# Rebalancing of the early top-k selection rounds across score tiles on the Vector engine

A Trainium2 kernel in raw Bass, reviewed for correctness before it was run.

## The reference

~~~python
import math
import jax, jax.numpy as jnp
from jax import lax
import numpy as np
D_MODEL = 1024
BATCH = 1
SEQ = 1024
DEPTH = 1
DEC_BATCH = 1
DEC_SEQ = 64
PAST_LEN = 512
CHUNK = 64
Q_BLOCK = 128
D_LRU = 1024
N_LRU_HEADS = 8
LRU_HEAD = D_LRU // N_LRU_HEADS
CONV_W = 4
LRU_C = 8.0
N_HEADS = 8
N_KV_HEADS = 2
HEAD_DIM = 128
GROUP = N_HEADS // N_KV_HEADS
D_ATT = N_HEADS * HEAD_DIM
KV_DIM = N_KV_HEADS * HEAD_DIM
N_IDX_HEADS = 8
IDX_DIM = 64
TOPK_MAX = 256
D_MIX = D_LRU + D_ATT
IN_SPLITS = (D_LRU, D_LRU, D_ATT, KV_DIM, KV_DIM, D_ATT, N_IDX_HEADS * IDX_DIM, IDX_DIM, N_IDX_HEADS)
IN_OFFSETS = (1024, 2048, 3072, 3328, 3584, 4608, 5120, 5184)
D_IN = 5192
EPS = 1e-6
kernel_name = "hybrid_rglru_dsa_stream_step"
def rms_norm(x, g):
    xf = x.astype(jnp.float32)
    y = xf * lax.rsqrt(jnp.mean(xf * xf, axis=-1, keepdims=True) + EPS)
    return (y * g.astype(jnp.float32)).astype(x.dtype)
def causal_conv(u, buf, w, b):
    T = u.shape[1]
    up = jnp.concatenate([buf.astype(u.dtype), u], axis=1)
    y = b
    for j in range(CONV_W):
        y = y + up[:, j:j + T] * w[j]
    return y, up[:, -(CONV_W - 1):]
def _lru_combine(left, right):
    a1, b1 = left
    a2, b2 = right
    return a1 * a2, a2 * b1 + b2
def rg_lru(u, h0, w_r, b_r, w_i, b_i, lam, reset_first):
    B, T, _ = u.shape
    uf = u.astype(jnp.float32)
    uh = uf.reshape(B, T, N_LRU_HEADS, LRU_HEAD)
    r = jax.nn.sigmoid(jnp.einsum('bthi,hij->bthj', uh, w_r.astype(jnp.float32)) + b_r.astype(jnp.float32)).reshape(B, T, D_LRU)
    gi = jax.nn.sigmoid(jnp.einsum('bthi,hij->bthj', uh, w_i.astype(jnp.float32)) + b_i.astype(jnp.float32)).reshape(B, T, D_LRU)
    log_a = -LRU_C * r * jax.nn.softplus(-lam.astype(jnp.float32))
    a = jnp.exp(log_a)
    mult = jnp.sqrt(-jnp.expm1(2.0 * log_a))
    if reset_first:
        mult = mult.at[:, 0].set(1.0)
    bterm = mult * gi * uf
    a_cum, b_cum = lax.associative_scan(_lru_combine, (a, bterm), axis=1)
    h = b_cum + a_cum * h0.astype(jnp.float32)[:, None]
    return h, h[:, -1]
def dsa_block(q, iq, iw, q_pos, k_all, v_all, ik_all, topk):
    B, Tq = q.shape[0], q.shape[1]
    L = k_all.shape[1]
    neg = jnp.finfo(jnp.float32).min
    key_pos = jnp.arange(L)
    adm = (key_pos[None, :] // CHUNK) <= (q_pos[:, None] // CHUNK)
    s = jnp.einsum('bthd,bsd->bths', iq.astype(jnp.float32), ik_all.astype(jnp.float32))
    score = jnp.einsum('bths,bth->bts', jax.nn.relu(s), iw.astype(jnp.float32))
    score = jnp.where(adm[None], score, neg)
    _, idx = lax.top_k(score, topk)
    valid = (idx // CHUNK) <= (q_pos[None, :, None] // CHUNK)
    kg = jax.vmap(lambda kk, ii: kk[ii])(k_all, idx)
    vg = jax.vmap(lambda vv, ii: vv[ii])(v_all, idx)
    qg = q.reshape(B, Tq, N_KV_HEADS, GROUP, HEAD_DIM).astype(jnp.float32)
    logits = jnp.einsum('bthgd,btkhd->bthgk', qg, kg.astype(jnp.float32)) * (HEAD_DIM ** -0.5)
    logits = jnp.where(valid[:, :, None, None, :], logits, neg)
    p = jax.nn.softmax(logits, axis=-1)
    o = jnp.einsum('bthgk,btkhd->bthgd', p, vg.astype(jnp.float32))
    return o.reshape(B, Tq, D_ATT)
def layer(x, c, conv_buf, h0, k_past, v_past, ik_past, pos0, reset_first,
          w_mod, b_mod, g_norm, w_in, conv_w, conv_b, w_r, b_r, w_i, b_i,
          lru_lambda, g_a, g_b, w_out):
    B, T, _ = x.shape
    dt = x.dtype
    mod = jax.nn.silu(c) @ w_mod + b_mod
    shift, scale, gate = jnp.split(mod, 3, axis=-1)
    hn = rms_norm(x, g_norm) * (1.0 + scale[:, None]) + shift[:, None]
    u = hn @ w_in
    xa, za, q, k, v, zb, iq, ik, iw = jnp.split(u, IN_OFFSETS, axis=-1)
    xa_c, conv_new = causal_conv(xa, conv_buf, conv_w, conv_b)
    h, h_last = rg_lru(xa_c, h0, w_r, b_r, w_i, b_i, lru_lambda, reset_first)
    ya = rms_norm(h.astype(dt), g_a) * jax.nn.silu(za)
    q = q.reshape(B, T, N_HEADS, HEAD_DIM)
    k = k.reshape(B, T, N_KV_HEADS, HEAD_DIM)
    v = v.reshape(B, T, N_KV_HEADS, HEAD_DIM)
    iq = iq.reshape(B, T, N_IDX_HEADS, IDX_DIM)
    iw = iw * ((N_IDX_HEADS * IDX_DIM) ** -0.5)
    k_all = jnp.concatenate([k_past.astype(dt), k], axis=1)
    v_all = jnp.concatenate([v_past.astype(dt), v], axis=1)
    ik_all = jnp.concatenate([ik_past.astype(dt), ik], axis=1)
    L = k_all.shape[1]
    topk = min(TOPK_MAX, L // 4)
    q_pos = pos0 + jnp.arange(T)
    if T >= Q_BLOCK and T % Q_BLOCK == 0:
        nblk = T // Q_BLOCK
        def to_blocks(a):
            return jnp.moveaxis(a.reshape((B, nblk, Q_BLOCK) + a.shape[2:]), 1, 0)
        ob = lax.map(lambda a: dsa_block(a[0], a[1], a[2], a[3], k_all, v_all, ik_all, topk),
                     (to_blocks(q), to_blocks(iq), to_blocks(iw), q_pos.reshape(nblk, Q_BLOCK)))
        ob = jnp.moveaxis(ob, 0, 1).reshape(B, T, D_ATT)
    else:
        ob = dsa_block(q, iq, iw, q_pos, k_all, v_all, ik_all, topk)
    yb = rms_norm(ob.astype(dt), g_b) * jax.nn.silu(zb)
    y = jnp.concatenate([ya, yb], axis=-1) @ w_out
    x_out = x + gate[:, None] * y
    return x_out, k, v, ik, h_last.astype(dt), conv_new
def setup_inputs(seed: int = 0) -> dict:
    key = jax.random.key(seed)
    ks = jax.random.split(key, 24)
    f32 = jnp.float32
    nrm = lambda k, s, sc: jax.random.normal(k, s, f32) * sc
    u = jax.random.uniform(ks[20], (DEPTH, D_LRU), f32, 0.9, 0.999)
    p = u ** (1.0 / LRU_C)
    lru_lambda = jnp.log(p) - jnp.log1p(-p)
    return {
        "x_prompt": nrm(ks[0], (BATCH, SEQ, D_MODEL), 1.0),
        "x_sample": nrm(ks[1], (DEC_BATCH, DEC_SEQ, D_MODEL), 1.0),
        "c_prompt": nrm(ks[2], (BATCH, D_MODEL), 1.0),
        "c_sample": nrm(ks[3], (DEC_BATCH, D_MODEL), 1.0),
        "cache_k": nrm(ks[4], (DEPTH, DEC_BATCH, PAST_LEN, N_KV_HEADS, HEAD_DIM), 1.0),
        "cache_v": nrm(ks[5], (DEPTH, DEC_BATCH, PAST_LEN, N_KV_HEADS, HEAD_DIM), 1.0),
        "cache_idx_k": nrm(ks[6], (DEPTH, DEC_BATCH, PAST_LEN, IDX_DIM), 1.0),
        "state_lru_h": nrm(ks[7], (DEPTH, DEC_BATCH, D_LRU), 0.5),
        "state_conv": nrm(ks[8], (DEPTH, DEC_BATCH, CONV_W - 1, D_LRU), 1.0),
        "w_mod": nrm(ks[9], (DEPTH, D_MODEL, 3 * D_MODEL), 0.5 * D_MODEL ** -0.5),
        "b_mod": nrm(ks[10], (DEPTH, 3 * D_MODEL), 0.02),
        "g_norm": 1.0 + nrm(ks[11], (DEPTH, D_MODEL), 0.02),
        "w_in": nrm(ks[12], (DEPTH, D_MODEL, D_IN), D_MODEL ** -0.5),
        "conv_w": nrm(ks[13], (DEPTH, CONV_W, D_LRU), CONV_W ** -0.5),
        "conv_b": nrm(ks[14], (DEPTH, D_LRU), 0.02),
        "w_r": nrm(ks[15], (DEPTH, N_LRU_HEADS, LRU_HEAD, LRU_HEAD), LRU_HEAD ** -0.5),
        "b_r": nrm(ks[16], (DEPTH, N_LRU_HEADS, LRU_HEAD), 0.02),
        "w_i": nrm(ks[17], (DEPTH, N_LRU_HEADS, LRU_HEAD, LRU_HEAD), LRU_HEAD ** -0.5),
        "b_i": nrm(ks[18], (DEPTH, N_LRU_HEADS, LRU_HEAD), 0.02),
        "lru_lambda": lru_lambda,
        "g_a": 1.0 + nrm(ks[19], (DEPTH, D_LRU), 0.02),
        "g_b": 1.0 + nrm(ks[21], (DEPTH, D_ATT), 0.02),
        "w_out": nrm(ks[22], (DEPTH, D_MIX, D_MODEL), D_MIX ** -0.5),
        "g_final": 1.0 + nrm(ks[23], (D_MODEL,), 0.02),
    }
def reference(x_prompt, x_sample, c_prompt, c_sample, cache_k, cache_v, cache_idx_k,
              state_lru_h, state_conv, w_mod, b_mod, g_norm, w_in, conv_w, conv_b,
              w_r, b_r, w_i, b_i, lru_lambda, g_a, g_b, w_out, g_final):
    dt = x_prompt.dtype
    Bp = x_prompt.shape[0]
    past_len = cache_k.shape[2]
    xp, xs = x_prompt, x_sample
    kp_l, vp_l, ikp_l, hp_l, cp_l = [], [], [], [], []
    ks_l, vs_l, iks_l, hs_l, cs_l = [], [], [], [], []
    for l in range(DEPTH):
        w = (w_mod[l], b_mod[l], g_norm[l], w_in[l], conv_w[l], conv_b[l], w_r[l], b_r[l],
             w_i[l], b_i[l], lru_lambda[l], g_a[l], g_b[l], w_out[l])
        xp, kp, vp, ikp, hp, cp = layer(
            xp, c_prompt,
            jnp.zeros((Bp, CONV_W - 1, D_LRU), dt), jnp.zeros((Bp, D_LRU), dt),
            jnp.zeros((Bp, 0, N_KV_HEADS, HEAD_DIM), dt), jnp.zeros((Bp, 0, N_KV_HEADS, HEAD_DIM), dt),
            jnp.zeros((Bp, 0, IDX_DIM), dt), 0, True, *w)
        xs, ks_, vs, iks, hs, cs = layer(
            xs, c_sample, state_conv[l], state_lru_h[l], cache_k[l], cache_v[l], cache_idx_k[l],
            past_len, False, *w)
        kp_l.append(kp); vp_l.append(vp); ikp_l.append(ikp); hp_l.append(hp); cp_l.append(cp)
        ks_l.append(ks_); vs_l.append(vs); iks_l.append(iks); hs_l.append(hs); cs_l.append(cs)
    y_prompt = rms_norm(xp, g_final)
    y_sample = rms_norm(xs, g_final)
    return (y_prompt, y_sample,
            jnp.stack(kp_l), jnp.stack(vp_l), jnp.stack(ikp_l), jnp.stack(hp_l), jnp.stack(cp_l),
            jnp.stack(ks_l), jnp.stack(vs_l), jnp.stack(iks_l), jnp.stack(hs_l), jnp.stack(cs_l))
_drawn_inputs = setup_inputs
def setup_inputs(seed=0):
    import zlib
    import numpy as np
    out = dict(_drawn_inputs(seed))
    spreads = {}
    factors = {'g_norm': 2.771, 'b_r': 8.0, 'b_i': 7.042, 'g_a': 8.0, 'g_b': 8.0, 'g_final': 2.902}
    for name, (base, spread) in spreads.items():
        noise = np.random.default_rng([zlib.crc32(name.encode()), seed]).standard_normal(out[name].shape)
        drawn = base * np.exp(spread * noise) if base else spread * noise
        out[name] = __import__('jax').numpy.asarray(drawn.astype(out[name].dtype))
    for name, factor in factors.items():
        out[name] = (out[name] * factor).astype(out[name].dtype)
    return out
~~~

## The kernel before

This version passed the check below.

Parts that the change does not touch are left out, as marked.

~~~python
import concourse.bass as bass
import concourse.mybir as mybir
import numpy as np
from concourse.alu_op_type import AluOpType as ALU
F32 = mybir.dt.float32
F32R = mybir.dt.float32r
BF16 = mybir.dt.bfloat16
ACT = mybir.ActivationFunctionType
AX = mybir.AxisListType
P = 128
D = 1024
KT = D // P
T_PROMPT = 1024
T_SAMPLE = 64
S0 = T_PROMPT + 4
TP = S0 + T_SAMPLE
NCH = 3
CH = TP // NCH
CHUNK = 64
PAST = 512
NKEY = T_PROMPT + PAST + T_SAMPLE
NH, NKV, GROUP = 8, 2, 4
IDX = 64
TOPK_P, TOPK_S = 256, 144
EPS = 1e-6
NEG = -3.4028234663852886e38
TAKEN = -3.0e38
BIAS = -1.0e30
SM_SCALE = P ** -0.5
IW_SCALE = (NH * IDX) ** -0.5
NT = 9
ROUND_ONE_TILES = (7, 6, 5, 4, 3, 2)
XA, ZA, QQ, KK, VV, ZB, IQ, IK = 0, 1024, 2048, 3072, 3328, 3584, 4608, 5120
V_SHIFT, V_SCALE, V_GATE, V_GN, V_CW, V_CB, V_LAM, V_BR, V_BI, V_GA, V_GB, V_H0, V_SC, V_DECAY, NVEC = (
    0, 8, 16, 24, 32, 64, 72, 80, 88, 96, 104, 112, 120, 144, 160)
J_IQ, J_Q, J_K, J_V, J_LRU, J_ZB, J_END = 1, 5, 13, 15, 17, 33, 41
S_LRU, S_ZB = 17, 49
SETS_PER_STEP = 4
def tile_at(i):
    return (i * P, P) if i < NT - 1 else (S0, T_SAMPLE)
def keys_of(i):
    return (0, P * (i + 1)) if i < NT - 1 else (T_PROMPT, PAST + T_SAMPLE)
def pieces_of(i):
    n = keys_of(i)[1]
    if n <= 512:
        return [(0, n)]
    return [(0, n // 2), (n // 2, n - n // 2)]
def score_at(i):
    if i == NT - 1:
        return sum(P * (t + 1) for t in range(2, 8))
    return sum(P * (t + 1) for t in range(2, i))
def bias_at(i):
    return sum(P * (t + 1) for t in range(min(i, NT - 1)))
SCORES = score_at(NT - 1) + PAST + T_SAMPLE
BIASES = bias_at(NT - 1) + PAST + T_SAMPLE
INDEX_TILES = (7, 6, 5, 4, 3, 2, 8)
POOL_TILES = (3, 8)
def index_units():
    parts = [[(i, h, p) for i in INDEX_TILES if (i in POOL_TILES) == pool for h in range(NH)
              for p in range(len(pieces_of(i)))] for pool in (False, True)]
    spread = [((n + 0.5) / len(part), unit) for part in parts for n, unit in enumerate(part)]
    return [unit for _, unit in sorted(spread)]
INDEX_UNITS = index_units()
def units_before(u):
    pool = INDEX_UNITS[u][0] in POOL_TILES
    return sum((i in POOL_TILES) == pool for i, _, _ in INDEX_UNITS[:u])
POOL_UNITS = sum(i in POOL_TILES for i, _, _ in INDEX_UNITS)
DVE_UNITS = len(INDEX_UNITS) - POOL_UNITS
Q_INSIDE = 2
Q_STEPS = [(b, c, k) for b in range(Q_INSIDE) for c in range(NCH) for k in range(KT)]
def q_step_after(u):
    return Q_STEPS[u // 2] if u % 2 and u // 2 < len(Q_STEPS) else None
PASSES = [(i, g) for i in (2, 8, 3, 4, 5, 6, 7, 1, 0) for g in range(NKV)]
SMALL_PASS = PASSES.index((1, 0))
def key_tiles(i):
    k0, n = keys_of(i)
    return [(k0 + P * t, min(P, n - P * t)) for t in range((n + P - 1) // P)]
OUT_ORDER = [(0, 0), (1, 0), (2, 0), (3, 0), (0, 1), (1, 1)]
for _t in range(4, NT):
    OUT_ORDER += [(_t, 0), (_t - 2, 1)]
OUT_ORDER += [(NT - 2, 1), (NT - 1, 1)]
WO_PASS = 4
INSIDE = 2
FILL_AFTER = {SMALL_PASS: 1, SMALL_PASS + 1: 2, SMALL_PASS + 2: 2, SMALL_PASS + 3: 4}
FILL_BEFORE = {SMALL_PASS + 1: 1, SMALL_PASS + 2: 3}
def attention_order():
    steps = [("head", u) for u in range(GROUP)] + [("turn", 0)]
    x = fills = 0
    def fill(n):
        nonlocal fills
        for _ in range(min(n, INSIDE * KT - fills)):
            steps.append(("fill", fills))
            fills += 1
            if fills % KT == 0:
                steps.append(("take", fills // KT - 1))
                steps.append(("prep", INSIDE + fills // KT - 1))
    for a, (i, g) in enumerate(PASSES):
        kts = len(key_tiles(i))
        more = a + 1 < len(PASSES)
        heads = [("head", u) for u in range(GROUP * (a + 1), GROUP * (a + 2))] if more else []
        at_once = -(-GROUP // max(1, kts - 2))
        for t in range(kts):
            last = t == kts - 1
            if last:
                steps += heads
                heads = []
                fill(FILL_BEFORE.get(a, 0))
            if more or not last:
                steps.append(("turn", x + 1))
                if a == SMALL_PASS - 1 and last:
                    steps.append(("prep", 0))
                if a == SMALL_PASS and last:
                    steps.append(("prep", 1))
            steps.append(("mix", x))
            x += 1
            steps += heads[:at_once]
            heads = heads[at_once:]
            fill(FILL_AFTER.get(a, 0))
        if not more:
            fill(INSIDE * KT)
        steps.append(("out", a))
    return steps
TURNS = [(a, t) for a, (i, g) in enumerate(PASSES) for t in range(len(key_tiles(i)))]
MOD_CHUNKS = 8
MOD_CH = 2 * D // MOD_CHUNKS
DVE_CHUNKS = (3, 4)
PE_CHUNKS = tuple(m for m in range(MOD_CHUNKS) if m not in DVE_CHUNKS)
DVE_COLS = slice(MOD_CH * DVE_CHUNKS[0], MOD_CH * (DVE_CHUNKS[-1] + 1))
EARLY_TILES = (0, 1, 2, 3)
LATE_TILES = (4, 5, 6, 7, 8)
POOL_LOW = (2, 5)
SHARED_ROUNDS = TOPK_S // 8
Q_ROUNDS = 12
TOPK_ROUNDS = TOPK_P // 8
LAST_ROUNDS = 4
FIRST_TILES = (7, 6)
FIRST_ROUNDS = (7, 7, 7, 6, 6, 6)
FIRST_SELECTION = 1 + max(units_before(u) for u, (i, _, _) in enumerate(INDEX_UNITS) if i in FIRST_TILES)
BEFORE_LRU = (ROUND_ONE_TILES, (5, 4, 3, 2))
EARLY = (5, 4, 3, 2)
LATE = ((7, 6), (7, 6, 3, 2))
PER_STEP = 2 * (len(EARLY) + sum(len(tiles) for tiles in LATE))
def build(nc, a):
    def sem(name):
        return nc.alloc_semaphore(name)
    base = (nc.sbuf_base + 31) // 32 * 32
    def at(name, shape, dt, off):
        return nc.alloc_sbuf_tensor_at(name, shape, dt, offset=off)
    def nbytes(shape, dt):
        n = 2 if dt == BF16 else 4
        for s in shape[1:]:
            n *= s
        return (n + 31) // 32 * 32
    class Zone:
        def __init__(self, start):
            self.start = self.end = start
        def take(self, name, shape, dt):
            t = at(name, shape, dt, self.end)
            self.end += nbytes(shape, dt)
            assert self.end <= nc.sbuf_usable_end, (name, self.end)
            return t
    keep = Zone(base)
    ident = keep.take("ident", [P, P], F32)
    ones = keep.take("ones", [P, P], F32)
    vec = keep.take("vec", [P, NVEC], F32)
    mod = keep.take("mod", [P, 16, 2], F32)
    shiftscale = keep.take("shiftscale", [P, KT, 2], F32)
    gate_cols = keep.take("gate_cols", [P, KT, 2], F32)
    silc = keep.take("silc", [P, KT, 2], F32)
    craw = keep.take("craw", [P, 2, KT], F32)
    conv_cols = keep.take("conv_cols", [P, NVEC // 8], F32)
    gate_cols_now = keep.take("gate_cols_now", [P, NVEC // 8], F32)
    soft = keep.take("soft", [P, 4, KT], F32)
    ssq = keep.take("ssq", [P, 3, NT], F32)
    norm_v = keep.take("norm_v", [P, NT], F32)
    norm_q = keep.take("norm_q", [P, NT], F32)
    norm_t = keep.take("norm_t", [P, NT], F32)
    rstd = keep.take("rstd", [P, 3, NT], F32)
    iw = keep.take("iw", [P, NT, NH], F32)
    small = keep.take("small", [P, 4, 8], F32)
    best = keep.take("best", [P, 7, 8], F32)
    held = soft[:, 0, 0:1]
    lasts = keep.take("lasts", [P, 8, 8], F32)
    lasts_t = keep.take("lasts_t", [64, P], F32)
    hsq = keep.take("hsq", [P, TP], F32)
    zone_scores = keep.end
    scores = keep.take("scores", [P, SCORES], F32)
    zone_h = keep.end
    zh = Zone(zone_h)
    h_hi = zh.take("h_hi", [P, KT, TP], F32R)
    h_lo = zh.take("h_lo", [P, KT, TP], F32R)
    z = Zone(zone_scores)
    x_diags = z.take("x_diags", [P, NT, P], F32)
    mod_rows = z.take("mod_rows", [P, 2 * D], F32)
    mod_acc = z.take("mod_acc", [P, 2, MOD_CH * len(DVE_CHUNKS)], F32)
    w_mod_raw = at("w_mod_raw", [P, KT, 2 * D], F32, zone_h)
    zone_w = zh.end
    zw = Zone(zone_w)
    w_raw = zw.take("w_raw", [P, 2, KT, P], F32)
    zone_wsplit = zw.end
    w_hi = zw.take("w_hi", [P, 2, KT, P], F32R)
    w_lo = zw.take("w_lo", [P, 2, KT, P], F32R)
    zone_s = zw.end
    zs = Zone(zone_s)
    stage = zs.take("stage", [P, 2, TP], F32)
    zone_x = zs.end
    z = Zone(zone_x)
    x_in = z.take("x_in", [P, NT, D], F32)
    x_t = z.take("x_t", [P, KT, TP], F32)
    vrows = z.take("vrows", [P, 2, P], F32)
    z = Zone(zone_x)
    iq_parts = z.take("iq_parts", [P, NH, TP], F32R)
    ik_hi = z.take("ik_hi", [P, NKEY], F32R)
    ik_lo = z.take("ik_lo", [P, NKEY], F32R)
    relu = z.take("relu", [P, 3, 512], F32)
    ikw_rows = z.take("ikw_rows", [P, NT, 72], F32)
    cache_ik = z.take("cache_ik", [P, 4, IDX], F32)
    relu_pool = z.take("relu_pool", [P, 2, 512], F32)
    z = Zone(zone_x)
    padded = z.take("padded", [P, TP + 4], F32)
    conv = z.take("conv", [P, TP], F32)
    conv_hi = z.take("conv_hi", [P, TP], F32R)
    conv_lo = z.take("conv_lo", [P, TP], F32R)
    gate_r = z.take("gate_r", [P, TP], F32)
    gate_i = z.take("gate_i", [P, TP], F32)
    decay_t = z.take("decay_t", [P, TP], F32)
    tanh_t = z.take("tanh_t", [P, TP], F32)
    mult = z.take("mult", [P, TP], F32)
    hidden = z.take("hidden", [P, TP], F32)
    silu_z = z.take("silu_z", [P, TP], F32)
    y_a = z.take("y_a", [P, TP], F32)
    gw_raw = z.take("gw_raw", [P, 2, P], F32)
    gw_hi = z.take("gw_hi", [P, 2, P], F32R)
    gw_lo = z.take("gw_lo", [P, 2, P], F32R)
    kv_rows = z.take("kv_rows", [P, 2, NT, P], F32)
    wg_raw = z.take("wg_raw", [P, KT, P], F32)
    zx = Zone(zone_x)
    k_hi = zx.take("k_hi", [P, NKV, NKEY], F32R)
    k_lo = zx.take("k_lo", [P, NKV, NKEY], F32R)
    v_hi = zx.take("v_hi", [P, 13, NKV * P], F32R)
    v_lo = zx.take("v_lo", [P, 13, NKV * P], F32R)
    zone_kv = zx.end
    z = Zone(zone_kv)
    k_raw = z.take("k_raw", [P, NKV, NKEY], F32)
    v_raw = at("v_raw", [P, 13, NKV * P], F32, zone_kv)
    z = Zone(max(z.end, zone_kv + nbytes([P, 13, 256], F32)))
    cache_k_rows = z.take("cache_k_rows", [P, 4, NKV * P], F32)
    z = Zone(zone_kv)
    q_raw = z.take("q_raw", [P, NH, P], F32)
    pt_lo = z.take("pt_lo", [P, 2, 512], F32R)
    q_hi = z.take("q_hi", [P, NH, P], F32R)
    q_lo = z.take("q_lo", [P, NH, P], F32R)
    diag_b = z.take("diag_b", [P, 4, P], F32)
    zone_bias = z.end
    bias = z.take("bias", [P, BIASES], BF16)
    z = Zone(zone_s)
    silu_zb = z.take("silu_zb", [P, NH, P], F32)
    y_b = z.take("y_b", [P, 512], F32)
    o_sq = z.take("o_sq", [P, 512], F32)
    z = Zone(zone_scores)
    probs_a = z.take("probs_a", [P, 4, D], F32)
    diag_a = z.take("diag_a", [P, 4, P], F32)
    probs_c = at("probs_c", [P, 8, 2 * P], F32, zone_scores)
    probs_b = at("probs_b", [P, 4, D], F32, zone_wsplit)
    z = Zone(zone_h)
    woa_hi = z.take("woa_hi", [P, KT, D], F32R)
    woa_lo = z.take("woa_lo", [P, KT, D], F32R)
    zone_pt = z.end
    pt_hi = z.take("pt_hi", [P, 2, 512], F32R)
    wo_raw = at("wo_raw", [P, 2, D], F32, zone_w)
    z = Zone(zone_x)
    wob_hi = z.take("wob_hi", [P, KT, D], F32R)
    wob_lo = z.take("wob_lo", [P, KT, D], F32R)
    gf_rows = z.take("gf_rows", [P, D], F32)
    z = Zone(zone_bias + nbytes([P, bias_at(2)], BF16))
    acc = [z.take("acc0", [P, D], F32), z.take("acc1", [P, D], F32), at("acc2", [P, D], F32, zone_pt)]
    x_res = at("x_res", [P, 2, D], F32, zone_w)
    y_fin = at("y_fin", [P, 2, D], F32, zone_s)
    z = Zone(zone_wsplit)
    y_hi = z.take("y_hi", [P, 2, KT, P], F32R)
    y_lo = z.take("y_lo", [P, 2, KT, P], F32R)
    z = Zone(zone_scores)
    gate_rows = z.take("gate_rows", [P, 2, D], F32)
    y_raw = z.take("y_raw", [P, 2, KT, P], F32)
    ps = nc.alloc_psum_tensor("ps", [P, 8, 512], F32)
    q_s = nc.dram_tensor("q_scratch", [NH, P, TP], F32, kind="Internal").ap()
    k_s = nc.dram_tensor("k_scratch", [NKV, P, TP], F32, kind="Internal").ap()
    zb_s = nc.dram_tensor("zb_scratch", [NH, P, TP], F32, kind="Internal").ap()
    y_s = nc.dram_tensor("y_scratch", [2, KT, P, TP], F32, kind="Internal").ap()
    w_in = a["w_in"].rearrange("l (k p) n -> p (l k) n", p=P)
    w_mod = a["w_mod"].rearrange("l (p k) n -> p (l k) n", k=KT)
    w_out = a["w_out"].rearrange("l (k p) n -> (l k) p n", p=P)
    def f32(ap):
        return ap.bitcast(F32)
    def row_slice(ap, i):
        p, s = ap
        return p[i * P:(i + 1) * P] if i < NT - 1 else s
    x_rows = (a["x_prompt"].rearrange("b t d -> (b t) d"), a["x_sample"].rearrange("b t d -> (b t) d"))
    y_rows = (a["y_prompt"].rearrange("b t d -> (b t) d"), a["y_sample"].rearrange("b t d -> (b t) d"))
    vec_in = sem("vec_in")
    c_in = sem("c_in")
    x_in_s = [sem(f"x_in{i}") for i in range(NT)]
    wmod_in = [sem(f"wmod_in{i}") for i in range(MOD_CHUNKS)]
    w_landed = [sem(f"w_landed{i}") for i in range(2)]
    w_hi_done = sem("w_hi_done")
    w_lo_done = sem("w_lo_done")
    set_ready = sem("set_ready")
    set_read = sem("set_read")
    const_done = sem("const_done")
    const_zero = sem("const_zero")
    vec_t = sem("vec_t")
    vec_done = sem("vec_done")
    init_done = sem("init_done")
    silc_done = sem("silc_done")
    sq_done = sem("sq_done")
    rs_step = sem("rs_step")
    rs_sqrt = sem("rs_sqrt")
    x_diag = sem("x_diag")
    mod_chunk = sem("mod_chunk")
    mod_rows_done = sem("mod_rows_done")
    mod_acc_step = sem("mod_acc_step")
    xt_ready = sem("xt_ready")
    xt_read = sem("xt_read")
    mod_ready = sem("mod_ready")
    mod_step = sem("mod_step")
    h_full = sem("h_full")
    h_hi_done = sem("h_hi_done")
    h_lo_done = sem("h_lo_done")
    h_lo_pool = sem("h_lo_pool")
    soft_act = sem("soft_act")
    soft_step = sem("soft_step")
    cik_in = sem("cik_in")
    cik_t = sem("cik_t")
    ik_t = sem("ik_t")
    ik_read = sem("ik_read")
    ik_parts = sem("ik_parts")
    iq_done = sem("iq_done")
# ... lines 338 to 431 left out
    with block:
# ... lines 433 to 1453 left out
        def _(dve):
            V = nc.vector
# ... lines 1456 to 1576 left out
            for u, (i, h, p_) in enumerate(INDEX_UNITS):
# ... lines 1578 to 1592 left out
                if v == 0:
                    dve.wait_ge(index_added, FIRST_SELECTION)
                    for tile in FIRST_TILES:
                        mask(tile)
                    dve.wait_ge(masked, len(FIRST_TILES))
                if v > 0 and v % 3 == 0 and v // 3 <= 2 * len(FIRST_ROUNDS):
                    step = v // 3 - 1
                    tile = FIRST_ROUNDS[step // 2]
                    w = scores[:, score_at(tile):score_at(tile) + keys_of(tile)[1]]
                    b = best[:, tile - 2, :]
# ... lines 1603 to 1609 left out
            for i in ROUND_ONE_TILES:
                if i not in FIRST_TILES:
                    mask(i)
            dve.wait_ge(masked, len(ROUND_ONE_TILES))
            def select_round(tiles, before):
# ... lines 1615 to 1622 left out
                for i in tiles:
                    V.match_replace(w[i][0], w[i][1], w[i][0], TAKEN).then_inc(select, 1)
            n_select = 1 + 2 * len(FIRST_ROUNDS)
            with dve.Fori(0, Q_ROUNDS) as i:
                select_round(INDEX_TILES, i * 14 + n_select)
# ... lines 1628 to 1680 left out
            n_select += 2 * (SHARED_ROUNDS - Q_ROUNDS)
            left = {i: TOPK_ROUNDS - Q_ROUNDS - FIRST_ROUNDS.count(i) - sum(i in tiles for tiles in BEFORE_LRU)
                    - KT * sum(i in tiles for tiles in (EARLY, *LATE)) for i in ROUND_ONE_TILES}
            def rounds_left(keep):
# ... lines 1685 to 1693 left out
                return n
            n_select = rounds_left(LAST_ROUNDS)
            dve.wait_ge(k_hi_done, 1)
            V.tensor_tensor(k_lo[:, 1, :], k_raw[:, 1, :], f32(k_hi[:, 1, :]), ALU.subtract).then_inc(k_lo_dve, 1)
# ... lines 1698 to 1828 left out
TURNS_UPTO = [sum(len(key_tiles(i)) for i, _ in PASSES[:p + 1]) for p in range(len(PASSES))]
_INS = ["x_prompt", "x_sample", "c_prompt", "c_sample", "cache_k", "cache_v", "cache_idx_k", "state_lru_h",
        "state_conv", "w_mod", "b_mod", "g_norm", "w_in", "conv_w", "conv_b", "w_r", "b_r", "w_i", "b_i",
        "lru_lambda", "g_a", "g_b", "w_out", "g_final"]
_OUTS = [("y_prompt", (1, T_PROMPT, D)), ("y_sample", (1, T_SAMPLE, D)),
# ... lines 1834 to 1837 left out
def kernel(**inputs):
# ... lines 1839 to 1842 left out
    for name in _INS:
        x = np.ascontiguousarray(inputs[name])
        arrays[f"in_{name}"] = x
        aps[name] = nc.dram_tensor(f"in_{name}", x.shape, mybir.dt.from_np(x.dtype), kind="ExternalInput").ap()
    for name, shape in _OUTS:
        aps[name] = nc.dram_tensor(f"out_{name}", shape, F32, kind="ExternalOutput").ap()
# ... lines 1849 to 1852 left out
~~~

## The change

Top-k selection takes eight scores per round with a max and a match_replace, and part of it is placed between the Vector engine's index-score units. The change lets query tile 5 join tiles 7 and 6 there: it is masked as soon as its scores are complete and receives two early rounds. The bookkeeping in `left` then asks for two fewer late rounds on tile 5. `LAST_ROUNDS` drops from 4 to 2, so fewer rounds stay behind the k split at the end of selection.

~~~diff
--- before.py
+++ after.py
@@ -131,11 +131,11 @@
 POOL_LOW = (2, 5)
 SHARED_ROUNDS = TOPK_S // 8
 Q_ROUNDS = 12
 TOPK_ROUNDS = TOPK_P // 8
-LAST_ROUNDS = 4
-FIRST_TILES = (7, 6)
-FIRST_ROUNDS = (7, 7, 7, 6, 6, 6)
+LAST_ROUNDS = 2
+FIRST_TILES = (7, 6, 5)
+FIRST_ROUNDS = (7, 7, 7, 6, 6, 6, 5, 5)
 FIRST_SELECTION = 1 + max(units_before(u) for u, (i, _, _) in enumerate(INDEX_UNITS) if i in FIRST_TILES)
 BEFORE_LRU = (ROUND_ONE_TILES, (5, 4, 3, 2))
 EARLY = (5, 4, 3, 2)
 LATE = ((7, 6), (7, 6, 3, 2))
~~~

## The check

The check is the build for the chip, then a run in the instruction-level simulator with its race detector on. The run must end, and the outputs must be finite and agree with the reference within bounds. The ways it can end:

A. it passes
B. a data race: two accesses to the same memory (SBUF, PSUM or DRAM) that nothing orders, a PSUM bank conflict among them
C. a semaphore race: a wait that different increments can meet, or an increment or clear that is not ordered with a wait and can change what the wait sees
D. deadlock or hang: instructions wait on each other for ever, whether the build finds the cycle, the simulator stops, or the run times out
E. NaN or inf turns up in an output or on the way
F. wrong values: finite, but they differ from the reference by more than the check allows
G. a read of memory that was never written or still holds another tile's data, or an access out of bounds
H. the build refuses the kernel: no space, an operand or instruction that the hardware rules do not allow, or a check of the builder such as low-precision accumulation
I. the chip stops the program with an error

## The review, before the run

**Least trusted place: the slots for the early rounds.** One selection instruction is issued per slot, under `if v > 0 and v % 3 == 0 and v // 3 <= 2 * len(FIRST_ROUNDS)`. That condition caps the number of steps but does not ensure that the loop offers enough trips. The definition of `v` is left out. However, `if v == 0` waits `index_added >= FIRST_SELECTION`, so `v` evidently counts units after the last unit of `FIRST_TILES`.

Unit counts: tiles 7, 6, 5 and 4 have two pieces and 8 heads, so 16 units each. Tile 2 has one piece, so 8 units. The Vector engine owns 72 units. Pool tiles 3 and 8 add 8 + 16 = 24, for 96 in all.

- Before: `FIRST_SELECTION` = 1 + 31 = 32, which leaves 40 Vector units. Six rounds need 12 steps, the last at v = 36. They fit.
- After: `FIRST_SELECTION` = 1 + 47 = 48, which leaves 24 Vector units. Eight rounds need 16 steps, the last at v = 48. Only about 8 steps (v = 3 to 24) are emitted.
- If `v` counts units of both engines, tile 5's last unit sits at u = 63 (47 Vector and 16 Pool units come before it). That leaves 32 trips, or at most 10 steps.
- If `v == 0` came earlier than unit 48, the Vector engine would wait on `index_added` increments from its own later instructions and would also stop.

The loop runs over `INDEX_UNITS` only, and no visible code emits leftover steps after it.

**Semaphore `select`.** The next phase assumes every step ran: `n_select = 1 + 2 * len(FIRST_ROUNDS)`, now 17 instead of 13. It is passed as `i * 14 + n_select` to `select_round`, whose `before` argument sets its waits. Roughly 8 expected increments are missing. The only visible increments come from this same Vector stream, in order, and later ones lie behind the wait. Each shared round adds 14 and raises the target by 14, so the deficit never closes. Even a wait that lagged by one sweep of seven tiles would not absorb a deficit of eight. The Vector engine stops around the first shared round, and the engines that wait for selection or k splits stop behind it.

**If those waits were absent,** values would be wrong. Four emitted rounds would be 7, 7, 7, 6, while `left` subtracts three for tile 6 and two for tile 5. The hang should come first.

**Checked and apparently safe:**
- `masked`: three masks are followed by a wait for 3, then the other three tiles by a wait for 6. This matches `len(ROUND_ONE_TILES)`.
- Tile 5 is masked only after all its units: `FIRST_SELECTION` of 48 covers tiles 7, 6 and 5 in Vector order, and neither Pool tile is included.
- `best[:, tile - 2, :]` for tile 5 is index 3 of 7. The score slice comes from `score_at(5)` and `keys_of(5)`, with no shape change.
- The planned round arithmetic balances. After the 12 shared rounds, 20 remain per prompt tile. Tiles 7 and 6 spend 3 + 1 + 16 and end at 0. Tile 5 spends 2 + 2 + 8 and leaves 8. Tile 4 leaves 10, and tiles 3 and 2 leave 2 each.
- `LAST_ROUNDS = 2` only moves the split. No negative count arises. The body of `rounds_left` is left out.
- No allocation, dtype or PSUM bank changes. SBUF size is unaffected.

**Remaining doubt:** a hidden assertion could refuse the build, or hidden lines after the step could drain the unfinished rounds. The few omitted lines look just large enough for the max and match_replace branches.

Chances: A 7%, B 2%, C 1%, D 84%, E 0.5%, F 3%, G 0.5%, H 2%, I 0%.

Forecast: D.

## The result

The version deadlocked.

~~~text
DeadlockException: Deadlock detected!
simulate(): machine quiescent with 18 timeline(s) still parked — deadlock:
  core 0 I-1626: parked on SemWait { wait: SyncWait { sync_type: semaphore, id: 173, ant_name: Some("taps"), wait_mode: sem_ge_imm, wait_value: Some(1), wait_reg: None }, receive_overhead_ns: 4 }
  core 0 I-7485: parked on SemWait { wait: SyncWait { sync_type: semaphore, id: 161, ant_name: Some("select"), wait_mode: sem_ge_reg, wait_value: None, wait_reg: Some("DVE_tmp_7482") }, receive_overhead_ns: 7 }
  core 0 I-7486: parked on DeviceAcquire { device: Engine { engine: DVE, component: WAIT_STAGE }, role: OTHER, parts: DeviceParts { mask: 65535, mode: 0 } }
  core 0 I-7487: parked on DeviceAcquire { device: Engine { engine: DVE, component: WAIT_STAGE }, role: OTHER, parts: DeviceParts { mask: 65535, mode: 0 } }
  core 0 I-7488: parked on DeviceAcquire { device: Engine { engine: DVE, component: WAIT_STAGE }, role: OTHER, parts: DeviceParts { mask: 65535, mode: 0 } }
  core 0 I-7489: parked on DeviceAcquire { device: Engine { engine: DVE, component: WAIT_STAGE }, role: OTHER, parts: DeviceParts { mask: 65535, mode: 0 } }
  core 0 I-7490: parked on DeviceAcquire { device: Engine { engine: DVE, component: WAIT_STAGE }, role: OTHER, parts: DeviceParts { mask: 65535, mode: 0 } }
  core 0 I-7491: parked on DeviceAcquire { device: Engine { engine: DVE, component: WAIT_STAGE }, role: OTHER, parts: DeviceParts { mask: 65535, mode: 0 } }
  core 0 I-7492: parked on DeviceAcquire { device: Engine { engine: DVE, component: WAIT_STAGE }, role: OTHER, parts: DeviceParts { mask: 65535, mode: 0 } }
  core 0 I-7494: parked on DeviceAcquire { device: Engine { engine: DVE, component: WAIT_STAGE }, role: OTHER, parts: DeviceParts { mask: 65535, mode: 0 } }
  core 0 I-766: parked on SemWait { wait: SyncWait { sync_type: semaphore, id: 175, ant_name: Some("gw_hi_done"), wait_mode: sem_ge_imm, wait_value: Some(1), wait_reg: None }, receive_overhead_ns: 35 }
  core 0 I-768: parked on DeviceAcquire { device: Engine { engine: Pool, component: WAIT_STAGE }, role: OTHER, parts: DeviceParts { mask: 65535, mode: 0 } }
  core 0 I-770: parked on DeviceAcquire { device: Engine { engine: Pool, component: WAIT_STAGE }, role: OTHER, parts: DeviceParts { mask: 65535, mode: 0 } }
  core 0 I-772: parked on DeviceAcquire { device: Engine { engine: Pool, component: WAIT_STAGE }, role: OTHER, parts: DeviceParts { mask: 65535, mode: 0 } }
  core 0 I-774: parked on DeviceAcquire { device: Engine { engine: Pool, component: WAIT_STAGE }, role: OTHER, parts: DeviceParts { mask: 65535, mode: 0 } }
[cut]
~~~

## The repair

A later version passed the same check. Against the failing version:

~~~diff
--- before.py
+++ after.py
@@ -127,20 +127,20 @@
 PE_CHUNKS = tuple(m for m in range(MOD_CHUNKS) if m not in DVE_CHUNKS)
 DVE_COLS = slice(MOD_CH * DVE_CHUNKS[0], MOD_CH * (DVE_CHUNKS[-1] + 1))
 EARLY_TILES = (0, 1, 2, 3)
 LATE_TILES = (4, 5, 6, 7, 8)
 POOL_LOW = (2, 5)
 SHARED_ROUNDS = TOPK_S // 8
 Q_ROUNDS = 12
 TOPK_ROUNDS = TOPK_P // 8
 LAST_ROUNDS = 2
-FIRST_TILES = (7, 6, 5)
-FIRST_ROUNDS = (7, 7, 7, 6, 6, 6, 5, 5)
+FIRST_TILES = (7, 6)
+FIRST_ROUNDS = (7, 7, 7, 6, 6, 6)
 FIRST_SELECTION = 1 + max(units_before(u) for u, (i, _, _) in enumerate(INDEX_UNITS) if i in FIRST_TILES)
 BEFORE_LRU = (ROUND_ONE_TILES, (5, 4, 3, 2))
 EARLY = (5, 4, 3, 2)
 LATE = ((7, 6), (7, 6, 3, 2))
 PER_STEP = 2 * (len(EARLY) + sum(len(tiles) for tiles in LATE))
 def build(nc, a):
     def sem(name):
         return nc.alloc_semaphore(name)
     base = (nc.sbuf_base + 31) // 32 * 32
~~~

## Why

**The fault.** The changed lines are `FIRST_TILES = (7, 6, 5)` and `FIRST_ROUNDS = (7, 7, 7, 6, 6, 6, 5, 5)`. The first makes the early selection start later. The second asks for more of it. The index loop no longer has enough trips, yet the count handed to the next phase assumes that every step was issued.

**The arithmetic.**
- The Vector engine owns tiles 7, 6, 5, 4 and 2, which is 16 + 16 + 16 + 16 + 8 = 72 units.
- `FIRST_SELECTION` was 32, and the change raises it to 48.
- The wait under `if v == 0:` ties `v` to that number, although its definition is left out. If `v` is the Vector unit number less `FIRST_SELECTION`, it used to end at 39 and now ends at 23.
- A step is issued at `v % 3 == 0`, up to `v // 3 <= 2 * len(FIRST_ROUNDS)`. Before, 12 steps needed v = 36. Now 16 steps need v = 48, and on that reading only v = 3 to 21 occur, which is seven steps.
- The passing version bounds the doubt if `v` counts Vector units. It needed v = 36, so any further lag in `v` is at most three units. If `v` is 0 already at the last unit of `FIRST_TILES`, it ends one higher, at 24. The new last value is then 20 to 24, which gives six to eight steps.

**The stop.** In code order the index loop comes first, with its early steps. Then comes `n_select = 1 + 2 * len(FIRST_ROUNDS)`, now 17. Then comes `with dve.Fori(0, Q_ROUNDS) as i:`, which calls `select_round(INDEX_TILES, i * 14 + n_select)`.

The waiter is the Vector engine in the later loop. What it waits for should have come from the earlier loop: some eight to ten `select` increments whose instructions were never emitted. No printed line of another engine raises `select`. The visible later increments, such as the one on `V.match_replace`, lie in the same in-order stream behind the wait. Each sweep adds 14 to the count and 14 to the target, so it cannot catch up.

The message fits. I-7485 waits on `select` with `sem_ge_reg` and `DVE_tmp_7482`, a value computed in a register as `i * 14 + n_select` would be. I-7486 to I-7492 and I-7494 are parked behind it on the DVE wait stage. The waits on `taps` and `gw_hi_done` look like engines stopped behind the Vector engine, but the lines that raise those semaphores are left out. The message rules out the other candidate, a Vector engine stopped at `index_added`.

**The repair.** Restoring `FIRST_TILES = (7, 6)` brings `FIRST_SELECTION` back to 32, so `v` again reaches 36. Restoring `FIRST_ROUNDS` brings the need back to 12 steps and `n_select` back to 13. This is a cure: the steps issued and the steps counted agree again, and `left` gives tile 5 its two rounds back through `FIRST_ROUNDS.count(i)`.

By the same counting, either line alone would still leave counted steps unissued. Three first tiles with six rounds need v = 36 of at most 24. Two first tiles with eight rounds need v = 48 of at most 40. These shortfalls are smaller than a sweep of seven tiles, so whether each would hang depends on the wait in `select_round`, which is left out. Neither was run.

`LAST_ROUNDS = 2` stays in the repaired version, which passes. It has nothing to do with the deadlock.

**Not settled.** The definition of `v`, the exact wait in `select_round`, the source of the leading 1 in `n_select`, and the trip on which the wait stopped are not shown.

## On a chip

It would hang on a chip as well: the wait asks for increments that no instruction ahead of it ever makes, and the Vector engine's queue is strictly in order. The Trainium skill's page "Debugging Trainium Hangs" names unsatisfiable semaphore waits as a cause of kernel hangs, which end in an execution timeout. No chip run is shown.

## The review in hindsight

The review was right in letter and in cause. The deciding step was to treat `v // 3 <= 2 * len(FIRST_ROUNDS)` as an upper limit that creates no trips. It then set the units left after `FIRST_SELECTION` (72 − 48 = 24) against the v = 48 that 16 steps require. Following the shortfall into `n_select` and the `i * 14 + n_select` target gave the semaphore that the tool later named.

One count may be off by one: "Only about 8 steps (v = 3 to 24) are emitted." If `v` is 0 at the first Vector unit after the last one of `FIRST_TILES`, 24 units end at v = 23, so the steps stop at v = 21 and number seven. If `v` is 0 at that last unit itself, the eight steps hold; the definition is left out. The remark "Four emitted rounds would be 7, 7, 7, 6" rests on that count. With seven steps the fourth round would be cut after its first half. The missing increments would then be about nine, not eight. The forecast does not depend on it.

The check that `LAST_ROUNDS = 2` only moves the split agrees with the repair, which keeps that value and passes.

## What to carry to other kernels

When work is threaded into slots of another loop, count the slots that remain after the starting point and compare them with the steps asked for. A guard such as `k <= n` limits the steps but does not guarantee them. A change that delays the start and lengthens the list spends the same slots twice. Where a later semaphore target is computed from the planned number, check it against the number of instructions actually emitted.
